# A change to a kernel

A Trainium2 kernel in raw Bass. Each change is traced through the code before it is run; then its result is given, and at the end why.

## The inputs

From the reference program:

~~~python
D_MODEL = 1024
BATCH = 1
SEQ = 256
DEPTH = 1
DEC_BATCH = 8
DEC_SEQ = 1
PAST_LEN = 2048
PAGE_SIZE = 128
N_MEM = 256
SB_HEADS = 8
SB_HEAD_DIM = 64
SB_WIDTH = SB_HEADS * SB_HEAD_DIM
SB_BLOCK = 128
SB_SCALE = SB_HEAD_DIM ** -0.5
SB_BIAS_INIT = -6.0
MEM_HEADS = 4
MEM_HEAD_DIM = 128
MEM_WIDTH = MEM_HEADS * MEM_HEAD_DIM
MEM_SCALE = MEM_HEAD_DIM ** -0.5
RW_HEADS = 8
RW_HEAD_DIM = 64
RW_WIDTH = RW_HEADS * RW_HEAD_DIM
DECAY_LORA = 64
AAA_LORA = 64
GATE_LORA = 128
RW_SPLITS = (RW_WIDTH, RW_WIDTH, RW_WIDTH, DECAY_LORA, AAA_LORA, GATE_LORA)
RW_SHIFT_WIDTH = sum(RW_SPLITS)
RW_GN_EPS = 64e-5
N_EXPERTS = 32
TOP_K = 4
D_FF = D_MODEL
SWIGLU_ALPHA = 1.702
SWIGLU_LIMIT = 7.0
MOE_BLOCK = 128
DN_ALPHA = (2 * DEPTH) ** 0.25
DN_BETA = (8 * DEPTH) ** -0.25
LN_EPS = 1e-5
IN_SPLITS = (SB_WIDTH, SB_WIDTH, SB_WIDTH, MEM_WIDTH, RW_SHIFT_WIDTH, D_MODEL, D_MODEL, D_MODEL)
IN_WIDTH = sum(IN_SPLITS)
kernel_name = 'stickbreak_rwkv7_memxattn_moe_deepnorm_step'
~~~

The reference program's inputs, by name, type and shape:

~~~text
x_prompt: float32 [1, 256, 1024]
x_sample: float32 [8, 1, 1024]
cache_sb_k: float32 [1, 160, 128, 8, 64]
cache_sb_v: float32 [1, 160, 128, 8, 64]
cache_mem_k: float32 [1, 8, 256, 4, 128]
cache_mem_v: float32 [1, 8, 256, 4, 128]
state_rw_shift: float32 [1, 8, 1792]
state_rw_wkv: float32 [1, 8, 8, 64, 64]
page_table: int32 [8, 16]
mem_prompt: float32 [1, 256, 1024]
w_in: float32 [1, 1024, 6912]
sb_bias: float32 [1, 8]
mu_rw: float32 [1, 1792]
w_decay0: float32 [1, 512]
w_decay2: float32 [1, 64, 512]
w_aaa0: float32 [1, 512]
w_aaa2: float32 [1, 64, 512]
w_gate2: float32 [1, 128, 512]
rw_k_k: float32 [1, 512]
rw_k_a: float32 [1, 512]
rw_r_k: float32 [1, 8, 64]
rw_gn_g: float32 [1, 512]
rw_gn_b: float32 [1, 512]
w_mem_kv: float32 [1, 1024, 1024]
w_sb_o: float32 [1, 512, 1024]
w_mem_o: float32 [1, 512, 1024]
w_rw_o: float32 [1, 512, 1024]
w_out: float32 [1, 1024, 1024]
ln1_g: float32 [1, 1024]
ln1_b: float32 [1, 1024]
w_router: float32 [1, 1024, 32]
b_router: float32 [1, 32]
w_gate_up: float32 [1, 32, 1024, 2048]
b_gate_up: float32 [1, 32, 2048]
w_down: float32 [1, 32, 1024, 1024]
b_down: float32 [1, 32, 1024]
ln2_g: float32 [1, 1024]
ln2_b: float32 [1, 1024]
~~~

## The kernel

This version passes the check below. Parts that the changes do not touch are left out, as marked.

~~~python
from contextlib import ExitStack
import numpy as np
import concourse.bass as bass
from concourse import mybir
F32 = mybir.dt.float32
I32 = mybir.dt.int32
ALU = mybir.AluOpType
ACT = mybir.ActivationFunctionType
AX = mybir.AxisListType
P = 128
D = 1024
KT = D // P
NP_TOK = 256
NB = 8
T = NP_TOK + NB
# ... lines 16 to 22 left out
RWT = 14
FT = 30
# ... lines 25 to 28 left out
SLOT = 4096
# ... lines 30 to 37 left out
DECAY = -float(np.exp(-0.5))
LIMIT = 7.0
SWA = 1.702
Q0, K0, V0, MQ0, RW0 = 0, 4, 8, 12, 16
# ... lines 42 to 59 left out
def ending_at(it, place):
    first, last = at_place(it, place)
    at, ends = 0, []
# ... lines 63 to 67 left out
def psum_plan():
    g = []
    add = lambda name, bank: g.append((name, bank))
# ... lines 71 to 97 left out
    for g4 in range(4):
# ... lines 99 to 101 left out
    for g4 in range(4):
        for hp in range(2):
            add(("cs", g4, hp), ((2, 4), (1, 0))[g4 % 2][hp])
    add("so_s", 5)
    for g4 in range(4):
# ... lines 107 to 118 stand in the diff
    add("so_sT", 2)
    add("mpTs", 4)
    for i in range(2):
        add(("mpv", i), (0, 6)[i])
    add("mo_s", 4)
# ... lines 124 to 130 stand in the diff
            turn += 1
    def grams(n):
        add(("tab",) + n, six[4])
        add(("tkv",) + n, six[5])
# ... lines 135 to 187 left out
class Chain:
    def __init__(self, eng, sem):
        self.eng, self.sem, self.at, self.n = eng, sem, 0, 0
    def __call__(self, ins):
        ins.then_inc(self.sem, 1)
        self.at = self.at + 1
        self.n += 1
        self.eng.wait_ge(self.sem, self.at)
def build(nc, A, O):
# ... lines 197 to 199 left out
    with ctx:
        def sb(name, shape, dt=F32):
            return ctx.enter_context(nc.sbuf_tensor(name, shape, dt))
        sems = {}
        def sem(name):
            if name not in sems:
                sems[name] = ctx.enter_context(nc.semaphore(name))
            return sems[name]
# ... lines 208 to 213 left out
        pT = proj[:, 0:FT * T].rearrange("p (f t) -> p f t", f=FT)
# ... lines 215 to 225 left out
        blk = sb("blk", [P, P])
# ... lines 227 to 230 left out
        scanm = sb("scan_keep", [P, NP_TOK])
        eps = sb("eps", [P, 2])
        pcol = sb("param_cols", [P, 42])
        shT = sb("shift_inT", [P, RWT, NB])
# ... lines 235 to 239 left out
        w_lora = sb("w_lora", [P, W5])
        w_gate2 = sb("w_gate2s", [P, W5])
# ... lines 242 to 246 left out
        def ar(off, *dims):
            n = int(np.prod(dims))
            assert off + n <= 19220
            v = arena[:, off:off + n]
            if len(dims) == 2:
                return v.rearrange("p (a b) -> p a b", a=dims[0])
            if len(dims) == 3:
                return v.rearrange("p (a b c) -> p a b c", a=dims[0], b=dims[1])
            return v
        ktok, vtok = ar(YB, 3, W5), ar(YB + 1536, 3, W5)
        mktok, mvtok = ar(YB + 3072, 2, W5), ar(YB + 4096, 2, W5)
        mkT = ar(YB + 5120, MH, NP_TOK)
        xr, memr = ar(0, 3, D), ar(3072, 2, D)
        shrow, prow = ar(7168, 1792), ar(8960, 128)
        same = [None] + [ar(9500 + 128 * i, P) for i in range(5)] + [blk[:]]
        sa_, sb_ = ar(0, 512), ar(512, 512)
# ... lines 263 to 272 stand in the diff
        orow = ar(12330, W5)
        LD, AA, KK, KM, GG, BON, T1, T2 = (ar(1056 * i, 4, T) for i in range(8))
        R0 = 8448
# ... lines 276 to 311 left out
        MU, DE0, AA0, KKp, KAp, RKp, GNG, GNB = 0, 14, 18, 22, 26, 30, 34, 38
# ... lines 313 to 317 left out
        def unit(name):
            at = page_place(name)
# ... lines 320 to 352 left out
        def take(eng, name):
            b, use = G.where[name]
            eng.wait_ge(full[b], use + 1)
            return bank[b]
        def gone(eng, name):
            b, use = G.where[name]
            eng.wait_ge(free[b], use + 1)
        def freed_by(name):
            return free[G.where[name][0]]
        kc = A["cache_sb_k"][0].rearrange("g p h d -> g p (h d)")
        vc = A["cache_sb_v"][0].rearrange("g p h d -> g p (h d)")
        def fetch_pages(eng, name, first, landed_sem):
# ... lines 365 to 367 left out
            src = kc if name[0] == "K" else vc
            for j in range(first, first + 2):
                at = 4 * name[1] + j
                page = eng.value_load(pages[0:1, at:at + 1], min_val=0, max_val=N_PAGES - 1)
                at_, c0 = page_place(name), 2048 * (page_place(name) % 2)
                eng.dma_start(ring[j:P:4, 2 + at_ // 2, c0:c0 + 2048], src[bass.ds(page, 1), :, :].rearrange("g (p t) n -> p (g t n)", t=4)).then_inc(
# ... lines 374 to 376 left out
        def load_columns(eng, name):
            if name[0] == "mkv":
                src, c0, w = mkv, 512 * name[1], 512
            else:
                c0 = 512 * name[1] if name[0] == "win" else GATE0 + 1024 * name[1] + 512 * name[2]
                src, w = win, min(512, GATE0 - c0) if name[0] == "win" else 512
            eng.dma_start(slot(name).rearrange("p (k n) -> p k n", k=KT)[:, :, 0:w], src[:, :, c0:c0 + w]).then_inc(
                landed[landed_count[name][0]], 16)
        col = lambda i: pcol[:, i:i + 1]
        block = ctx.enter_context(nc.Block())
        @block.sync
        def _(sp):
# ... lines 389 to 398 left out
            def load_cache(name):
                src = mkc if name[0] == "mK" else mvc
                for b in range(4):
                    sp.dma_start(slot(name).rearrange("p (b m n) -> p b m n", b=4, m=2)[:, b], src[:, 4 * name[1] + b]).then_inc(
                        landed[IN_SLOT[name]], 16)
            def load_rows(name):
                src = wo[name[1]] if name[0] == "wo" else wout[:, 4 * name[1]:4 * name[1] + 4, :]
                sp.dma_start(slot(name).rearrange("p (k n) -> p k n", k=4), src).then_inc(landed[IN_SLOT[name]], 16)
# ... lines 407 to 424 left out
            sp.dma_start(w_lora[0:64, :], A["w_decay2"][0]).then_inc(sem("lora_in"), 16)
            sp.dma_start(w_lora[64:128, :], A["w_aaa2"][0]).then_inc(sem("lora_in"), 16)
            sp.dma_start(w_gate2[:], A["w_gate2"][0]).then_inc(sem("lora_in"), 16)
# ... lines 428 to 439 left out
            for i in range(2):
                for u in (28 + 2 * i, 29 + 2 * i):
                    sp.wait_ge(*last_reader(("V", u)))
# ... lines 443 to 450 left out
            def pair_loads(p, it, first=False):
                for c in range(12):
# ... lines 453 to 459 left out
                    if j < 4:
                        src = wgu[bass.ds(e, 1), :, SLOT * j:SLOT * j + SLOT]
                    else:
                        src = wdn[bass.ds(e, 1), :, j - 4, :]
                    sp.dma_start(moe_slot[j], src.rearrange("e p n -> p (e n)")).then_inc(sem(f"expert{j}_landed"), 16)
# ... lines 465 to 473 left out
            for i, tt in enumerate(H1_ORDER):
                t0, rows = TOK[tt]
                dst = O["y_prompt"][0, t0:t0 + rows, :] if tt < 2 else O["y_sample"].rearrange("b s d -> (b s) d")
                for half in range(2):
                    c = slice(512 * half, 512 * half + 512)
                    sp.wait_ge(sem("y_ready"), 2 * i + half + 1)
                    sp.dma_start(dst[:, c], yacc[0:rows, tt, c]).then_inc(sem("y_out"), 16)
            sp.wait_ge(sem("y_out"), 96)
        @block.gpsimd
        def _(g):
# ... lines 484 to 491 left out
            g.sem_inc(sem("ident_ready"), 1)
            def second_half(name):
                fetch_pages(g, name, 2, f"pool_page{page_place(name)}_landed")
# ... lines 495 to 506 left out
            g.sem_inc(sem("tri_ready"), 1)
# ... lines 508 to 513 left out
            for i in range(6):
                lo = ident[:] if i == 0 else same[i]
                g.tensor_tensor(lev[i][:], same[i + 1], lo, ALU.subtract).then_inc(sem("masks"), 1)
# ... lines 517 to 541 left out
            for u in range(4, 10):
                second_half(("K", u))
            own_rows(m_page[:], 40, 0, SBH)
            for u in range(10, 16):
                second_half(("K", u))
            own_rows(m_mem[0], 36, 0, MH)
            for u in range(16, 22):
                second_half(("K", u))
            own_rows(m_mem[1], 36, 16, MH)
# ... lines 551 to 557 stand in the diff
            n_out = 0
            for tt in range(3):
                gone(g, ("kt", tt))
                gone(g, ("vt", tt))
            for nm, src in (("sb_k", ktok), ("sb_v", vtok)):
                out(O[nm + "_prompt"][0, 0].rearrange("(t p) h d -> p t (h d)", p=P), src[:, 0:2, :])
                out(O[nm + "_sample"][0].rearrange("b s h d -> b (s h d)"), src[0:NB, 2, :])
# ... lines 565 to 567 left out
            for j in range(4):
                gone(g, ("shift_out", j))
            out(O["mem_k"][0, 0].rearrange("(t p) h d -> p t (h d)", p=P), mktok)
            out(O["mem_v"][0, 0].rearrange("(t p) h d -> p t (h d)", p=P), mvtok)
# ... lines 572 to 581 stand in the diff
            def gated(br, tiles):
                g.wait_ge(sem("gates_ready"), br + 1)
                for dt in tiles:
                    gone(g, ("o", br, dt))
# ... lines 586 to 593 left out
            g.wait_ge(sem("kk_sq"), 1)
# ... lines 595 to 604 left out
            g.sem_inc(sem("arena_clear"), 1)
# ... lines 606 to 615 left out
            for dst, nm in ((lng, "ln1_g"), (lnb, "ln1_b"), (ln2g, "ln2_g"), (ln2b, "ln2_b")):
                g.dma_start(dst, A[nm][0].partition_broadcast(P)).then_inc(sem("ln_in"), 16)
# ... lines 618 to 622 left out
            for r in range(4):
                c0 = 1024 * (r // 2)
                g.dma_start(bup[NE * r:NE * r + NE, :], A["b_gate_up"][0][:, c0:c0 + 1024]).then_inc(sem("bias_in2"), 16)
# ... lines 626 to 629 left out
            g.sem_inc(sem("y_moved"), 1)
            g.wait_ge(sem("out_done"), 16 * n_out)
        @block.tensor
        def _(pe):
            opened = [0] * 8
            def start(name):
                b, use = G.where[name]
                assert opened[b] == use, name
                opened[b] += 1
                if use:
                    pe.wait_ge(free[b], use)
                return bank[b]
            def done(name, ins):
                ins.then_inc(full[G.where[name][0]], 1)
# ... lines 644 to 740 left out
            def branches(first, last):
                at = 0
                for name in beside():
                    kind, br, dt = name
                    n = KT if kind == "gate" else 4
                    lo, hi = max(first - at, 0), min(last - at, n)
                    at += n
                    if lo >= hi:
                        continue
                    b = start(name) if lo == 0 else bank[G.where[name][0]]
                    if kind == "gate":
                        arrived(pe, ("gate", br, dt // 4))
                        w = slot(("gate", br, dt // 4)).rearrange("p (k n) -> p k n", k=KT)[:, :, (dt % 4) * P:(dt % 4) * P + P]
                        src = xT
                    else:
                        arrived(pe, ("wo", br))
                        w = slot(("wo", br)).rearrange("p (k n) -> p k n", k=4)[:, :, dt * P:dt * P + P]
                        f0 = (Q0, MQ0)[br]
                        src = pT[:, f0:f0 + 4, :]
                    for k in range(lo, hi):
                        ins = mm(b[:, 0:T], w[:, k, :], src[:, k, :], k == 0, k == n - 1)
                    if hi == n:
                        done(name, ins)
# ... lines 764 to 805 left out
            def memory_turn(h):
                pe.wait_ge(sem("mp"), h + 1)
                b = start(("mpT", h))
                for mt in range(2):
                    for qt in range(2):
                        last = tr(b[:, 256 * mt + qt * P:256 * mt + qt * P + P], mp[:, qt, mt * P:mt * P + P])
                done(("mpT", h), last)
            def memory_values(h):
                gone(pe, ("mpT", h))
                b = start(("mo", h))
                for mt in range(2):
                    last = mm(b[:, 0:256], mvtok[:, mt, h * P:h * P + P], mpT[:, mt, :], mt == 0, mt == 1)
# ... lines 818 to 823 stand in the diff
            scores(2)
            scores(3)
            branches(0, 8)
            sample_values(1)
            branches(8, 12)
            sample_values(2)
            branches(12, 16)
            sample_values(3)
            branches(16, 20)
            sample_values(4)
            branches(20, 24)
# ... lines 835 to 863 left out
            branches(36, 40)
# ... lines 865 to 868 left out
            branches(40, 44)
            sample_values(16, 17)
            memory_values(0)
            branches(44, 48)
            sample_values(18)
            memory_scores(1)
# ... lines 875 to 880 stand in the diff
            memory_query(3)
            sample_values(21)
            memory_values(1)
            branches(52, 56)
            sample_values(22)
# ... lines 886 to 891 stand in the diff
            sample_values(24, 25)
            memory_values(2)
            memory_query(5)
            branches(60, 64)
            sample_values(26)
# ... lines 897 to 902 stand in the diff
            memory_values(3)
            memory_query(7)
            sample_values(30, 31)
            sample_sum(6)
            sample_sum(7)
            pe.wait_ge(sem("zm"), 1)
            b = start("mzT")
            for mt in range(2):
                last = tr(b[0:32, mt * P:mt * P + P], zm[:, mt, :])
# ... lines 912 to 923 left out
            pe.wait_ge(sem("mps"), 1)
# ... lines 925 to 930 left out
            for i in range(2):
# ... lines 932 to 934 left out
                for mt in range(2):
                    for q in range(4):
                        last = mm(b[32 * q:32 * q + 32, :], mpTs[:, mt, :], v[:, q, mt, :], mt == 0, mt == 1)
                done(("mpv", i), last)
            b = start("mo_s")
            for i in range(2):
                gone(pe, ("mpv", i))
# ... lines 942 to 976 stand in the diff
            pe.wait_ge(sem("s_new"), 1)
            for j in range(8):
                b = start(("so_out", j))
# ... lines 980 to 983 left out
            for hp in range(2):
                rows = slice(64 * hp, 64 * hp + 64)
# ... lines 986 to 998 left out
            def gram(n, nm, hp):
# ... lines 1000 to 1003 left out
                for i, lr in enumerate({"g1": ("BA", "AB"), "g2": ("BR", "KA"), "g3": ("KR",)}[nm]):
                    for tl in range(2):
                        c0 = 256 * i + P * tl
# ... lines 1007 to 1024 left out
            for it, n in enumerate(RW_PARTS):
# ... lines 1026 to 1064 left out
                for tl in range(2):
                    for hp in range(2):
                        u, c0 = 2 * hp + tl, 64 * (2 * tl + hp)
# ... lines 1068 to 1080 left out
                for tl in range(2):
                    for hp in range(2):
                        u, c0 = 2 * hp + tl, 64 * (2 * tl + hp)
# ... lines 1084 to 1338 left out
        def _(act):
            link = Chain(act, sem("act_chain"))
            def move(name, dst, src_of, func=ACT.Copy, **k):
                b = take(act, name)
                act.activation(dst, src_of(b), func, **k).then_inc(freed_by(name), 1)
            for k in range(0, KT, 2):
                move(("xT", k), xT[:, k, :], lambda b: b[:, 0:T])
            def exp_pages(i):
                act.wait_ge(sem("negabs_s"), i + 1)
                act.activation(sa_, sa_, ACT.Exp).then_inc(sem("exp_s"), 1)
            def log_pages(i):
                act.wait_ge(sem("exp_s"), i + 1)
                act.activation(sa_, sa_, ACT.Ln, bias=1.0).then_inc(sem("ln_s"), 1)
            def page_weights(i):
                act.wait_ge(sem("arg_s"), i + 1)
                act.activation(zs[:].rearrange("p b n h -> p (b n h)")[:, 512 * i:512 * i + 512], sa_, ACT.Exp).then_inc(sem("w_s"), 1)
# ... lines 1355 to 1384 left out
            def gate_sums(br, tiles):
                for dt in tiles:
                    move(("gate", br, dt), gate_at(dt), lambda b: b[:, 0:T])
            def gate_sigmoid(br):
                gone(act, ("gate", br, KT - 2))
                gone(act, ("gate", br, KT - 1))
                act.activation(gates, gates, ACT.Sigmoid).then_inc(sem("gates_ready"), 1)
# ... lines 1392 to 1395 left out
            def exp_scores(g4):
                act.wait_ge(sem("negabs_p"), g4 + 1)
                act.activation(nps[g4], nps[g4], ACT.Exp).then_inc(sem("exp_n"), 1)
            def log_scores(g4):
                act.wait_ge(sem("exp_n"), g4 + 1)
                act.activation(nps[g4], nps[g4], ACT.Ln, bias=1.0).then_inc(sem("ln_p"), 1)
            def weights(g4):
                act.wait_ge(sem("arg_p"), g4 + 1)
                act.activation(zps[g4], zps[g4], ACT.Exp).then_inc(sem("exp_p"), 1)
            def values(g4):
                move(("so", g4), pT[:, Q0 + g4, 0:256], lambda b: b[:, 0:256])
            def memory_weights(h):
                act.wait_ge(sem("mem_max"), h + 1)
                b = take(act, ("mz", h))
                for qt in range(2):
                    ins = act.activation(mp[:, qt, :], b[:, 256 * qt:256 * qt + 256], ACT.Exp, scale=MEM_SCALE,
                                         bias=mst[:, 2 + qt:3 + qt], accum_out=mst[:, 4 + qt:5 + qt])
                ins.then_inc(freed_by(("mz", h)), 1)
            def memory_turned(h):
                move(("mpT", h), mpT.rearrange("p a b -> p (a b)"), lambda b: b[:, :])
            def memory_values(h):
                move(("mo", h), pT[:, MQ0 + h, 0:256], lambda b: b[:, 0:256])
# ... lines 1418 to 1422 left out
            gate_sums(0, (0,))
# ... lines 1424 to 1426 left out
            gate_sums(0, (1, 2))
            page_weights(1)
            gate_sums(0, (3,))
            for g4 in range(4):
# ... lines 1431 to 1445 stand in the diff
            b = take(act, "mzT")
            act.activation(mps[0:32, :], b[0:32, 0:256], ACT.Exp, scale=MEM_SCALE, bias=mst[0:32, 8:9],
                           accum_out=mst[0:32, 9:10]).then_inc(freed_by("mzT"), 1)
            for dt in range(2):
                move(("o", 0, dt), mergedT[:, dt, :], lambda b: b[:, 0:T])
            move("mpTs", mpTs.rearrange("p a b -> p (a b)"), lambda b: b[:, 0:64])
# ... lines 1452 to 1454 left out
            move("mo_sT", pT[:, MQ0:MQ0 + 4, NP_TOK:T], lambda b: b[:, 0:32].rearrange("p (t b) -> p t b", t=4))
            gate_sigmoid(0)
            def beside_moves(it, place):
                for kind, br, dt in ending_at(it, place):
                    if kind == "o":
                        if dt >= 3:
                            act.wait_ge(sem("branch_summed"), KT + dt - 2)
                        move(("o", 1, dt), o_mem[dt % 3], lambda b: b[:, 0:T])
# ... lines 1463 to 1490 stand in the diff
            gate_sums(1, (6, 7))
            gate_sigmoid(1)
            for j in range(8):
                move(("so_out", j), SN[0:64, 4 * (j % 2):4 * (j % 2) + 4, j // 2, :],
                     lambda b: b[0:64, :].rearrange("p (i n) -> p i n", i=4))
            act.wait_ge(sem("hats"), 1)
            for hp in range(2):
                rows = slice(64 * hp, 64 * hp + 64)
                move(("ys", hp), T1[rows, :, 256:T], lambda b: b[rows, 0:32].rearrange("p (t b) -> p t b", t=4))
            act.wait_ge(sem("arena_clear"), 2)
            def deviations(tiles):
                for t in tiles:
                    move(("gv", t), T2[:, t, :], lambda b: b[:, 0:T], ACT.Sqrt, bias=eps[:, 0:1])
# ... lines 1504 to 1527 left out
            def norm_deviation(i):
# ... lines 1529 to 1531 left out
                src = (xres if i < 3 else yacc)
                link(act.activation(sq[0:rows, :], src[0:rows, tt, :], ACT.Square, bias=st_[0:rows, 8 * tt + 3:8 * tt + 4],
                                    accum_out=st_[0:rows, 8 * tt + 1:8 * tt + 2]))
                act.activation(st_[0:rows, 8 * tt + 2:8 * tt + 3], st_[0:rows, 8 * tt + 1:8 * tt + 2], ACT.Sqrt,
                               scale=1.0 / D, bias=eps[0:rows, 1:2]).then_inc(sem("deviation"), 1)
# ... lines 1537 to 1554 left out
            def pair(it, gathers, more=True):
                def gate(u):
                    act.wait_ge(sem("g_ready"), it * 4 + (u + 1))
                    act.activation(sg[u % 2], gb[u % 2], ACT.Sigmoid, scale=SWA).then_inc(sem("sg_ready"), 1)
# ... lines 1559 to 1581 left out
            act.sem_inc(sem("hT_ready"), 1)
# ... lines 1583 to 1596 left out
        def _(v):
            link = Chain(v, sem("dve_chain"))
            tt_, ts, stt = v.tensor_tensor, v.tensor_scalar, v.scalar_tensor_tensor
            def move(name, dst, src_of):
                b = take(v, name)
                v.tensor_copy(dst, src_of(b)).then_inc(freed_by(name), 1)
# ... lines 1603 to 1606 left out
            def page_scores(u):
# ... lines 1608 to 1615 left out
                if j == 3:
                    prod_.then_inc(freed_by(("qb", b_)), 1)
# ... lines 1618 to 1622 left out
            def page_logits(i):
# ... lines 1624 to 1629 left out
                stt(sa_, half_of(i), -1.0, half_of(i), ALU.mult, ALU.min).then_inc(sem("negabs_s"), 1)
# ... lines 1631 to 1646 left out
            def page_arguments(i):
                b = take(v, ("cs_s", i))
                by_token = lambda a: a.rearrange("p (a t h) -> p a t h", t=4, h=SBH)
                tt_(by_token(sa_), by_token(half_of(i)),
                    b[:, 0:P].rearrange("p (a h) -> p a h", h=SBH).unsqueeze(2).to_broadcast([P, 16, 4, SBH]),
                    ALU.subtract).then_inc(freed_by(("cs_s", i)), 1)
                gone(v, ("cs_s", i))
                v.sem_inc(sem("arg_s"), 1)
# ... lines 1655 to 1667 left out
            v.tensor_copy(psh[:], pT[:, RW0:FT, 255:T]).then_inc(sem("shift_cut"), 1)
            for u in range(29, 32):
                page_scores(u)
            def minus_size(g4):
                for hp in range(2):
                    gone(v, ("z", g4, hp))
                stt(nps[g4], zps[g4], -1.0, zps[g4], ALU.mult, ALU.min).then_inc(sem("negabs_p"), 1)
# ... lines 1675 to 1683 left out
            def less_later(g4):
                for hp in range(2):
                    b = take(v, ("cs", g4, hp))
                    tt_(zps[g4][:, hp, :], zps[g4][:, hp, :], b[:, 0:384], ALU.subtract).then_inc(freed_by(("cs", g4, hp)), 1)
                for hp in range(2):
                    gone(v, ("cs", g4, hp))
                ts(zps[g4], zps[g4], 0.0, None, ALU.min).then_inc(sem("arg_p"), 1)
# ... lines 1691 to 1693 left out
            def keep_own(bq):
# ... lines 1695 to 1697 left out
                tt_(pvm[bq % 2], b[:, :], m_page[:], ALU.mult).then_inc(freed_by(("pv", bq)), 1)
                gone(v, ("pv", bq))
                v.sem_inc(sem("pv_kept"), 1)
            def cached_scores(b_):
# ... lines 1702 to 1705 left out
                tt_(k, k, q[:, :].unsqueeze(1).to_broadcast([P, 2, W5]), ALU.mult).then_inc(freed_by(("mqb", b_)), 1)
# ... lines 1707 to 1712 left out
            def memory_max(h):
                b = take(v, ("mz", h))
                link(v.reduce_max(mst[:, 0:2], b[:, :].rearrange("p (a b) -> p a b", a=2), AX.X))
                ts(mst[:, 2:4], mst[:, 0:2], -MEM_SCALE, None, ALU.mult).then_inc(sem("mem_max"), 1)
            def memory_norm(h):
# ... lines 1718 to 1721 left out
                ins.then_inc(sem("mp"), 1)
# ... lines 1723 to 1728 left out
            v.wait_ge(sem("masks"), 7)
# ... lines 1730 to 1736 left out
            less_later(2)
            less_later(3)
            causal_weights(0)
            causal_weights(1)
# ... lines 1741 to 1764 stand in the diff
            v.wait_ge(sem("mk_used"), 2)
            v.sem_inc(sem("zm"), 1)
            b = take(v, "mzT")
            link(v.reduce_max(mst[0:32, 10:11], b[0:32, 0:256], AX.X))
            ts(mst[0:32, 8:9], mst[0:32, 10:11], -MEM_SCALE, None, ALU.mult).then_inc(sem("mem_max_s"), 1)
            gone(v, "mzT")
            link(v.reciprocal(mst[0:32, 11:12], mst[0:32, 9:10]))
            ts(mps[0:32, :], mps[0:32, :], mst[0:32, 11:12], None, ALU.mult).then_inc(sem("mps"), 1)
            v.wait_ge(*full_of("so_s"))
# ... lines 1774 to 1825 stand in the diff
            tt_(AA[:, :, pr], AA[:, :, pr], T1[:, :, pr], ALU.mult)
            tt_(KM[:, :, pr], KM[:, :, pr], T1[:, :, pr], ALU.mult)
            tt_(R[:, :, pr], R[:, :, pr], LD[:, :, pr], ALU.mult).then_inc(sem("hats"), 1)
            sv1 = lambda a, t: a[:, t, NP_TOK:T].unsqueeze(2).to_broadcast([P, NB, 64])
            for t in range(4):
                gone(v, ("st", t))
            for t in range(4):
                ins = tt_(S1[:, t], St[:, t], sv1(KK, t), ALU.mult)
# ... lines 1834 to 1837 left out
            for nm, coef, op in (("sa", AA, ALU.subtract), ("vb", KM, ALU.add)):
                for t in range(4):
                    b = take(v, (nm, t))
                    tt_(S1[:, t], b[:, :].rearrange("p (b v) -> p b v", b=NB), sv1(coef, t), ALU.mult).then_inc(freed_by((nm, t)), 1)
# ... lines 1842 to 1849 left out
            v.wait_ge(sem("arena_clear"), 2)
# ... lines 1851 to 1857 left out
            def first_blocks(it):
                n = RW_PARTS[it]
                for hp in range(2):
# ... lines 1861 to 1863 left out
                    tt_(Tm[:, u], part(b, 1), m2(m_lo), ALU.mult).then_inc(freed_by(("g1", hp) + n), 1)
# ... lines 1865 to 1870 left out
            def other_products(it):
                n = RW_PARTS[it]
                for hp in range(2):
# ... lines 1874 to 1876 left out
                    tt_(AK[:, u], part(b, 1), m2(m_up), ALU.mult).then_inc(freed_by(("g2", hp) + n), 1)
                for hp in range(2):
                    u = slice(2 * hp, 2 * hp + 2)
                    b = take(v, ("g3", hp) + n)
                    tt_(RKs[it % 2][:, u], part(b, 0), m2(m_upi), ALU.mult).then_inc(freed_by(("g3", hp) + n), 1)
            def centre(t):
                b = take(v, ("gm", t))
                tt_(T1[:, t, :], T1[:, t, :], b[:, 0:T], ALU.subtract).then_inc(freed_by(("gm", t)), 1)
                gone(v, ("gm", t))
                tt_(T2[:, t, :], T1[:, t, :], T1[:, t, :], ALU.mult).then_inc(sem("y_sq"), 1)
            def normed(tiles):
# ... lines 1888 to 1897 left out
                for t in tiles:
                    tt_(R[:, t, :], T1[:, t, :], GG[:, t, :], ALU.mult).then_inc(sem("rw_tile"), 1)
            first_blocks(0)
            for it, n in enumerate(RW_PARTS):
# ... lines 1902 to 1904 left out
                for lv in range(5):
                    if lv < 4:
                        next_level(it, lv + 1)
                        b = take(v, ("TX", lv) + n)
                        tt_(Tm, Tm, b[:, :].rearrange("p (a b) -> p a b", a=4), ALU.add).then_inc(freed_by(("TX", lv) + n), 1)
                        gone(v, ("TX", lv) + n)
                    b = take(v, ("XT", lv) + n)
                    tt_(Tt, Tt, b[:, :].rearrange("p (a b) -> p a b", a=4), ALU.add).then_inc(freed_by(("XT", lv) + n), 1)
# ... lines 1913 to 1919 left out
                def decay_state(cc):
                    c = 2 * tt + cc
                    b = take(v, ("dS", cc) + n)
                    tt_(tS, b[:, 0:256].rearrange("p (a b) -> p a b", a=2), Sb[c % 3][:, 2 * hh:2 * hh + 2, :],
                        ALU.add).then_inc(freed_by(("dS", cc) + n), 1)
# ... lines 1925 to 1927 left out
                for cc in range(2):
# ... lines 1929 to 1934 left out
                    tt_(Us.rearrange("p a b -> p (a b)")[rows], b[rows, 0:256], Zs.rearrange("p a b -> p (a b)")[rows],
                        ALU.add).then_inc(freed_by(("U", cc) + n), 1)
# ... lines 1937 to 1946 left out
            for dt in range(KT):
                b = take(v, ("o", 2, dt))
                tt_(gate_at(dt), b[:, 0:T], gate_at(dt), ALU.mult).then_inc(freed_by(("o", 2, dt)), 1)
                gone(v, ("o", 2, dt))
                link(tt_(mergedT[:, dt, :], mergedT[:, dt, :], gate_at(dt), ALU.add))
            v.sem_inc(sem("merged"), 1)
            stat_of = lambda tt, j: st_[0:TOK[tt][1], 8 * tt + j:8 * tt + j + 1]
            def norm_mean(tt, halves):
                if halves == 2:
                    ts(stat_of(tt, 3), stat_of(tt, 0), stat_of(tt, 5), -1.0 / D, ALU.add, ALU.mult).then_inc(sem("mean"), 1)
                else:
                    ts(stat_of(tt, 3), stat_of(tt, 0), -1.0 / D, None, ALU.mult).then_inc(sem("mean"), 1)
            natural = lambda a: a.rearrange("r (p k) -> r p k", k=KT)
            def norm_apply(x, tt, i, g_, b_, ready):
# ... lines 1961 to 1964 left out
                if i % 3:
                    v.wait_ge(sem(ready), (i % 3) * (1 if i < 3 else 2))
# ... lines 1967 to 1969 left out
                if i < 3:
                    stt(h1[0:rows, tt, :].rearrange("r (k p) -> r p k", k=KT), natural(u), s(4), natural(b_[0:rows, :]),
                        ALU.mult, ALU.add).then_inc(sem(ready), 1)
# ... lines 1973 to 2141 left out
    arrays, ins = {}, {}
# ... lines 2143 to 2145 left out
        ins[name] = nc.dram_tensor(f"in_{name}", a.shape, mybir.dt.from_np(a.dtype), kind="ExternalInput").ap()
# ... lines 2147 to 2150 left out
~~~

## The check

Each version is built for the chip and then run in the instruction-level simulator with its race detector on. The run must end, and the outputs must be finite and agree with the reference within bounds. A version can fail by a data race, a semaphore race, a deadlock, NaN or inf, wrong values, a read of memory that it has not written, or a refusal by the build. The simulator fills memory that was never written with NaN and refuses most reads of bytes that still belong to an earlier tile.

## Change 1, to the kernel above

~~~diff
--- before.py
+++ after.py
@@ -107,12 +107,18 @@
         add(("so", g4), (2, 4, 1, 0)[g4])
     for b in range(NB):
         add(("pv", b), 6 + b % 2)
+    after_gate = {5: ("dec", "aaa", "gr"), 6: ("kn",), 7: ("bon",)}
     for i, name in enumerate(beside()):
         add(name, 3 if i < KT else (3, 7)[i % 2])
+        if i in after_gate:
+            add(("mo", i - 5), 4)
+            for nm in after_gate[i]:
+                for t in range(4):
+                    add((nm, t), (3, 4)[t % 2])
+    add(("mo", 3), 4)
     for h in range(MH):
         add(("mz", h), 1)
         add(("mpT", h), 2)
-        add(("mo", h), 4)
     for b in range(NB):
         add(("mqb", b), 0)
     add("mzT", 1)
@@ -124,7 +130,7 @@
     add("mo_sT", 2)
     six = (0, 1, 2, 4, 5, 6)
     turn = 0
-    for nm, n in (("dec", 4), ("aaa", 4), ("gr", 4), ("kn", 4), ("bon", 4), ("st", 4), ("sa", 4), ("vb", 4),
+    for nm, n in (("st", 4), ("sa", 4), ("vb", 4),
                   ("so_out", 8), ("ys", 2)):
         for t in range(n):
             add((nm, t), six[turn % 6])
@@ -263,10 +269,10 @@
         spx = ar(1024, 4, PAGES // 4, SBH)
         in_order, turned_ge, later = ar(5200, P), ar(5400, P), ar(12880, P)
         zps, nps = ([ar((3072, 4608, 6144, 1536)[g] + 768 * i, 2, 384) for g in range(4)] for i in range(2))
-        mp = ar(0, 2, NP_TOK)
-        mpT = ar(512, 2, NP_TOK)
-        mst = ar(1024, 16)
-        zm, mps, mpTs = ar(1040, 2, 32), ar(1104, NP_TOK), ar(1360, 2, 32)
+        mp = ar(8448, 2, NP_TOK)
+        mpT = ar(8960, 2, NP_TOK)
+        mst = ar(9472, 16)
+        zm, mps, mpTs = ar(9488, 2, 32), ar(9552, NP_TOK), ar(9808, 2, 32)
         shout = ar(7680, 1792)
         m_mem = [ar(10200 + 512 * i, W5) for i in range(2)]
         pvm = [ar(11300 + 512 * i, W5) for i in range(2)]
@@ -551,7 +557,7 @@
             g.sem_inc(sem("masks"), 1)
             for u in range(22, 32):
                 second_half(("K", u))
-            for u in range(12):
+            for u in range(6):
                 second_half(("V", u))
             def out(dst, src):
                 g.dma_start(dst, src).then_inc(sem("out_done"), 16)
@@ -572,10 +578,12 @@
             out(O["shift_prompt"][0], shout[0:1, :])
             out(O["shift_sample"][0], shout[1:9, :])
             n_out += 8
-            for u in range(12, 32):
+            for u in range(6, 12):
                 second_half(("V", u))
             g.wait_ge(sem("out_done"), 16 * n_out)
             g.sem_inc(sem("arena_clear"), 1)
+            for u in range(12, 32):
+                second_half(("V", u))
             g.wait_ge(sem("rw_clear"), 1)
             g.dma_start(SN[0:64].rearrange("v b t (hp k) -> v (b t hp) k", hp=2),
                         A["state_rw_wkv"][0].rearrange("b h v k -> v (b h) k")).then_inc(sem("state_in"), 16)
@@ -818,6 +826,21 @@
                 done(("mo", h), last)
             def memory_query(bq):
                 q_broadcast(("mqb", bq), MQ0, NP_TOK + bq)
+            def low_rank():
+                pe.wait_ge(sem("lora_in"), 48)
+                pe.wait_ge(sem("lora_act"), 2)
+                for nm, rows in (("dec", slice(0, 64)), ("aaa", slice(64, 128))):
+                    for t in range(4):
+                        b = start((nm, t))
+                        done((nm, t), mm(b[:, 0:T], w_lora[rows, t * P:t * P + P], pT[rows, 28, :], True, True))
+                for t in range(4):
+                    b = start(("gr", t))
+                    done(("gr", t), mm(b[:, 0:T], w_gate2[:, t * P:t * P + P], pT[:, 29, :], True, True))
+            def over_heads(nm, src, ready, mat=blk):
+                pe.wait_ge(sem(ready), 1)
+                for t in range(4):
+                    b = start((nm, t))
+                    done((nm, t), mm(b[:, 0:src.shape[2]], mat[:], src[:, t, :], True, True))
             scores(0)
             scores(1)
             sample_values(0)
@@ -875,6 +898,7 @@
             memory_query(2)
             sample_values(19)
             sample_sum(3)
+            low_rank()
             memory_turn(1)
             branches(48, 52)
             sample_values(20)
@@ -886,6 +910,8 @@
             memory_scores(2)
             sample_values(23)
             sample_sum(4)
+            pe.wait_ge(sem("masks"), 7)
+            over_heads("kn", T1, "kk_sq")
             memory_turn(2)
             memory_query(4)
             branches(56, 60)
@@ -897,6 +923,7 @@
             memory_scores(3)
             sample_values(27)
             sample_sum(5)
+            over_heads("bon", T1, "rk_prod")
             memory_turn(3)
             memory_query(6)
             sample_values(28, 29)
@@ -942,35 +969,19 @@
                 last = mm(b[0:NB, :], pick4[:, 4 - 4 * i:12 - 4 * i], pvm[i], i == 0, i == 1)
             done("mo_s", last)
             row_to_features("mo_sT", "mo_s")
-            pe.wait_ge(sem("lora_in"), 48)
-            pe.wait_ge(sem("lora_act"), 2)
-            for nm, rows in (("dec", slice(0, 64)), ("aaa", slice(64, 128))):
-                for t in range(4):
-                    b = start((nm, t))
-                    done((nm, t), mm(b[:, 0:T], w_lora[rows, t * P:t * P + P], pT[rows, 28, :], True, True))
-            for t in range(4):
-                b = start(("gr", t))
-                done(("gr", t), mm(b[:, 0:T], w_gate2[:, t * P:t * P + P], pT[:, 29, :], True, True))
-            def over_heads(nm, src, ready, mat=blk):
-                pe.wait_ge(sem(ready), 1)
-                for t in range(4):
-                    b = start((nm, t))
-                    done((nm, t), mm(b[:, 0:src.shape[2]], mat[:], src[:, t, :], True, True))
-            pe.wait_ge(sem("masks"), 7)
-            over_heads("kn", T1, "kk_sq")
-            branches(80, 128)
-            over_heads("bon", T1, "rk_prod")
-            branches(128, 144)
+            branches(80, 112)
             pe.wait_ge(sem("state_in"), 16)
             for t in range(4):
                 b = start(("st", t))
                 for bq in range(NB):
                     last = tr(b[:, 64 * bq:64 * bq + 64], SN[0:64, bq, t, :], 64)
                 done(("st", t), last)
-            branches(144, 160)
+            branches(112, 136)
             flat = lambda a: a.rearrange("p t b v -> p t (b v)")
             over_heads("sa", flat(S1), "s_kk")
+            branches(136, 148)
             over_heads("vb", flat(S2), "s_v")
+            branches(148, 160)
             for h in range(MH):
                 gone(pe, ("mo", h))
             gone(pe, "mo_sT")
@@ -1431,15 +1442,41 @@
                 weights(g4)
             for g4 in range(4):
                 values(g4)
+            act.wait_ge(sem("arena_clear"), 1)
             memory_weights(0)
             gate_sums(0, (4,))
-            for h in range(3):
-                memory_turned(h)
-                memory_values(h)
-                gate_sums(0, (5 + h,))
-                memory_weights(h + 1)
+            memory_turned(0)
+            memory_values(0)
+            gate_sums(0, (5,))
+            memory_weights(1)
+            act.wait_ge(sem("mixed"), 1)
+            act.activation(pT[0:64, 28, :], pT[0:64, 28, :], ACT.Tanh).then_inc(sem("lora_act"), 1)
+            act.activation(pT[:, 29, :], pT[:, 29, :], ACT.Sigmoid).then_inc(sem("lora_act"), 1)
+            for t in range(4):
+                move(("dec", t), LD[:, t, :], lambda b: b[:, 0:T], ACT.Sigmoid, bias=col(DE0 + t))
+            for t in range(4):
+                move(("aaa", t), AA[:, t, :], lambda b: b[:, 0:T], ACT.Sigmoid, bias=col(AA0 + t))
+            for t in range(4):
+                move(("gr", t), GG[:, t, :], lambda b: b[:, 0:T])
+            memory_turned(1)
+            memory_values(1)
+            gate_sums(0, (6,))
+            memory_weights(2)
+            for t in range(4):
+                move(("kn", t), T2[:, t, :], lambda b: b[:, 0:T], ACT.Sqrt)
+            memory_turned(2)
+            memory_values(2)
+            gate_sums(0, (7,))
+            memory_weights(3)
             memory_turned(3)
             memory_values(3)
+            act.wait_ge(sem("cum"), 1)
+            act.activation(T2[:, :, 0:256], T2[:, :, 0:256], ACT.Exp, scale=DECAY)
+            act.activation(LD[:, :, 256:T], LD[:, :, 256:T], ACT.Exp, scale=DECAY)
+            act.activation(LD[:, :, 0:256], T1[:, :, 0:256], ACT.Exp, scale=DECAY).then_inc(sem("act_chain"), 1)
+            link.at = link.at + 1
+            act.wait_ge(sem("act_chain"), link.at)
+            act.activation(T1[:, :, 0:256], T1[:, :, 0:256], ACT.Exp, scale=-DECAY).then_inc(sem("decays"), 1)
             move("so_s", orow[0:NB, :], lambda b: b[0:NB, :])
             move("so_sT", pT[:, Q0:Q0 + 4, NP_TOK:T], lambda b: b[:, 0:32].rearrange("p (t b) -> p t b", t=4))
             act.wait_ge(sem("mem_max_s"), 1)
@@ -1463,28 +1500,10 @@
                     else:
                         act.wait_ge(sem("branch_summed"), 2 * KT)
                         gate_sums(2, (dt,))
-            act.wait_ge(sem("mixed"), 1)
-            act.activation(pT[0:64, 28, :], pT[0:64, 28, :], ACT.Tanh).then_inc(sem("lora_act"), 1)
-            act.activation(pT[:, 29, :], pT[:, 29, :], ACT.Sigmoid).then_inc(sem("lora_act"), 1)
-            for t in range(4):
-                move(("dec", t), LD[:, t, :], lambda b: b[:, 0:T], ACT.Sigmoid, bias=col(DE0 + t))
-            for t in range(4):
-                move(("aaa", t), AA[:, t, :], lambda b: b[:, 0:T], ACT.Sigmoid, bias=col(AA0 + t))
-            for t in range(4):
-                move(("gr", t), GG[:, t, :], lambda b: b[:, 0:T])
-            for t in range(4):
-                move(("kn", t), T2[:, t, :], lambda b: b[:, 0:T], ACT.Sqrt)
             for dt in range(4, KT):
                 move(("o", 0, dt), mergedT[:, dt, :], lambda b: b[:, 0:T])
             act.wait_ge(sem("branch_summed"), 8)
             gate_sums(1, range(4))
-            act.wait_ge(sem("cum"), 1)
-            act.activation(T2[:, :, 0:256], T2[:, :, 0:256], ACT.Exp, scale=DECAY)
-            act.activation(LD[:, :, 256:T], LD[:, :, 256:T], ACT.Exp, scale=DECAY)
-            act.activation(LD[:, :, 0:256], T1[:, :, 0:256], ACT.Exp, scale=DECAY).then_inc(sem("act_chain"), 1)
-            link.at = link.at + 1
-            act.wait_ge(sem("act_chain"), link.at)
-            act.activation(T1[:, :, 0:256], T1[:, :, 0:256], ACT.Exp, scale=-DECAY).then_inc(sem("decays"), 1)
             gate_sums(1, (4, 5))
             for t in range(4):
                 move(("st", t), St[:, t].rearrange("p b v -> p (b v)"), lambda b: b[:, :])
@@ -1741,24 +1760,72 @@
             keep_own(2)
             causal_weights(2)
             causal_weights(3)
+            R, Kx, Vx = pT[:, RW0:RW0 + 4, :], pT[:, 20:24, :], pT[:, 24:28, :]
+            def mix(g0):
+                n = min(4, RWT - g0)
+                p = pT[:, RW0 + g0:RW0 + g0 + n, :]
+                d = T1[:, 0:n, :]
+                tt_(d[:, :, 1:256], p[:, :, 0:255], p[:, :, 1:256], ALU.subtract)
+                ts(d[:, :, 0:1], p[:, :, 0:1], -1.0, None, ALU.mult)
+                link(tt_(d[:, :, 256:T], shT[:, g0:g0 + n, :], p[:, :, 256:T], ALU.subtract))
+                for i in range(n):
+                    ins = stt(p[:, i, :], d[:, i, :], col(MU + g0 + i), p[:, i, :], ALU.mult, ALU.add)
+                link(ins)
+            def per_tile(dst, src, c0, op=ALU.mult, op1=None, s2=None):
+                for t in range(4):
+                    if op1 is None:
+                        ins = ts(dst[:, t, :], src[:, t, :], col(c0 + t), None, op)
+                    else:
+                        ins = ts(dst[:, t, :], src[:, t, :], s2, col(c0 + t), op, op1)
+                return ins
             memory_max(0)
             cached_scores(0)
             memory_norm(0)
+            gone(v, "shift_in")
+            for g4 in range(4):
+                gone(v, ("so", g4))
+            mix(12)
+            v.sem_inc(sem("mixed"), 1)
             keep_own(3)
             cached_scores(1)
             memory_max(1)
+            mix(4)
             cached_scores(2)
             memory_norm(1)
+            mix(0)
             keep_own(4)
+            mix(8)
             cached_scores(3)
+            link(per_tile(KK, Kx, KKp))
+            tt_(T1, KK, KK, ALU.mult).then_inc(sem("kk_sq"), 1)
             memory_max(2)
             memory_norm(2)
             keep_own(5)
+            for t in range(4):
+                gone(v, ("kn", t))
+            link(ts(T2, T2, 1e-12, None, ALU.max))
+            link(v.reciprocal(T2, T2))
+            link(tt_(KK, KK, T2, ALU.mult))
+            for t in range(4):
+                gone(v, ("aaa", t))
+            link(per_tile(T2, AA, KAp, ALU.add, ALU.mult, -1.0))
+            link(stt(KM, T2, 1.0, Kx, ALU.add, ALU.mult))
+            link(tt_(T1, R, KM, ALU.mult))
+            per_tile(T1, T1, RKp).then_inc(sem("rk_prod"), 1)
             cached_scores(4)
             cached_scores(5)
             memory_max(3)
             memory_norm(3)
             keep_own(6)
+            for t in range(4):
+                b = take(v, ("bon", t))
+                tt_(BON[:, t, :], b[:, 0:T], Vx[:, t, :], ALU.mult).then_inc(freed_by(("bon", t)), 1)
+            link(tt_(AA, KK, AA, ALU.mult))
+            for t in range(4):
+                gone(v, ("dec", t))
+                ins = v.tensor_tensor_scan(T1[:, t, 0:256], scanm[:], LD[:, t, 0:256], 0.0, ALU.mult, ALU.add)
+            link(ins)
+            tt_(T2[:, :, 0:256], T1[:, :, 0:256], LD[:, :, 0:256], ALU.subtract).then_inc(sem("cum"), 1)
             cached_scores(6)
             cached_scores(7)
             keep_own(7)
@@ -1774,52 +1841,9 @@
             for i in range(2):
                 b = take(v, ("mpv", i))
                 tt_(pvm[i], b[:, :], m_mem[i], ALU.mult).then_inc(freed_by(("mpv", i)), 1)
-            gone(v, "shift_in")
             v.wait_ge(*full_of("mo_sT"))
             v.wait_ge(sem("arena_clear"), 1)
             v.sem_inc(sem("rw_clear"), 1)
-            for g0 in (12, 4, 0, 8):
-                n = min(4, RWT - g0)
-                p = pT[:, RW0 + g0:RW0 + g0 + n, :]
-                d = T1[:, 0:n, :]
-                tt_(d[:, :, 1:256], p[:, :, 0:255], p[:, :, 1:256], ALU.subtract)
-                ts(d[:, :, 0:1], p[:, :, 0:1], -1.0, None, ALU.mult)
-                link(tt_(d[:, :, 256:T], shT[:, g0:g0 + n, :], p[:, :, 256:T], ALU.subtract))
-                for i in range(n):
-                    ins = stt(p[:, i, :], d[:, i, :], col(MU + g0 + i), p[:, i, :], ALU.mult, ALU.add)
-                link(ins)
-                if g0 == 12:
-                    v.sem_inc(sem("mixed"), 1)
-            R, Kx, Vx = pT[:, RW0:RW0 + 4, :], pT[:, 20:24, :], pT[:, 24:28, :]
-            def per_tile(dst, src, c0, op=ALU.mult, op1=None, s2=None):
-                for t in range(4):
-                    if op1 is None:
-                        ins = ts(dst[:, t, :], src[:, t, :], col(c0 + t), None, op)
-                    else:
-                        ins = ts(dst[:, t, :], src[:, t, :], s2, col(c0 + t), op, op1)
-                return ins
-            link(per_tile(KK, Kx, KKp))
-            tt_(T1, KK, KK, ALU.mult).then_inc(sem("kk_sq"), 1)
-            for t in range(4):
-                gone(v, ("kn", t))
-            link(ts(T2, T2, 1e-12, None, ALU.max))
-            link(v.reciprocal(T2, T2))
-            link(tt_(KK, KK, T2, ALU.mult))
-            for t in range(4):
-                gone(v, ("aaa", t))
-            link(per_tile(T2, AA, KAp, ALU.add, ALU.mult, -1.0))
-            link(stt(KM, T2, 1.0, Kx, ALU.add, ALU.mult))
-            link(tt_(T1, R, KM, ALU.mult))
-            per_tile(T1, T1, RKp).then_inc(sem("rk_prod"), 1)
-            for t in range(4):
-                b = take(v, ("bon", t))
-                tt_(BON[:, t, :], b[:, 0:T], Vx[:, t, :], ALU.mult).then_inc(freed_by(("bon", t)), 1)
-            link(tt_(AA, KK, AA, ALU.mult))
-            v.wait_ge(sem("masks"), 7)
-            for t in range(4):
-                ins = v.tensor_tensor_scan(T1[:, t, 0:256], scanm[:], LD[:, t, 0:256], 0.0, ALU.mult, ALU.add)
-            link(ins)
-            tt_(T2[:, :, 0:256], T1[:, :, 0:256], LD[:, :, 0:256], ALU.subtract).then_inc(sem("cum"), 1)
             v.wait_ge(sem("decays"), 1)
             pr = slice(0, 256)
             stt(KK[:, :, pr], KK[:, :, pr], -1.0, T2[:, :, pr], ALU.mult, ALU.mult)
~~~

### Trace

1. Diff, hunk by hunk.
 - `psum_plan`: after beside indices 5, 6 and 7, adds `mo` 0, 1 and 2 (bank 4) and the groups dec/aaa/gr, kn and bon on banks (3,4). `mo` 3 follows. The `six` rotation now begins at `st`.
 - Arena: `mp` 8448, `mpT` 8960, `mst` 9472, `zm` 9488, `mps` 9552, `mpTs` 9808.
 - gpsimd: V halves 6..31 move behind the outputs, and V 12..31 behind `arena_clear`.
 - PE: `low_rank`, kn and bon move between the sample and memory steps. Later pieces become 80-112, `st`, 112-136, `sa`, 136-148, `vb`, 148-160.
 - ACT: `arena_clear` wait, the lora functions, dec/aaa/gr/kn moves and decays move earlier.
 - Vector: mixing, KK, KM, BON and the scan move among the memory steps.

2. PSUM order in banks 3 and 4. `branches(44,48)` closes gate 0/5 (units 40..48) and `memory_values(0)` has issued. `low_rank` follows, then gate 0/6, mo 1, kn, gate 0/7, mo 2, bon, mo 3. This is the plan's order in each bank, so `assert opened[b] == use` holds there. The shorter `six` list keeps the PE order st, sa, vb.

3. Do the new arena places overlap live data? T2 ends at 7392+1056 = 8448, where `mp` starts. `shout` covers 7680..9472, and `mst` starts at 9472. ACT's write of `mp` follows `act.wait_ge(sem("arena_clear"), 1)`, which comes after `out_done`. `same[1]` starts at 9500 under `zm`. Vector has already passed `v.wait_ge(sem("masks"), 7)`, and `mps` is written after `mem_max_s`. The writer of `zm` is left out. On the printed lines no clash appears.

4. Early T1, KK and LD. T1 (6336..7392) covers zps/nps 2. Vector first executes `gone(v, ("so", g4))` for all four, so PE has read the weights. `gone(v, "shift_in")` precedes the read of `shT`. `LD` covers `sa_`, whose last reader, `page_weights(1)`, is earlier on ACT and shown complete by ACT's own waits for the `so` groups, which come through `exp_p` and `w_p`. ACT's T2 write over `shout` follows the same `arena_clear` wait. `scanm` lost the nearby masks wait, but line 723 waits for 7 earlier on Vector.

5. Can the first interleaving block? For `low_rank`, Vector signals `mixed` before `memory_max(1)`. ACT's `memory_weights(1)` gets that maximum, then runs Tanh and Sigmoid and drains dec, aaa and gr. Gate 5 and mo 0 were drained before, so banks 3 and 4 are free. The place of the `lora_in` loads relative to the V loads on sync is left out.

6. For kn, `kk_sq` needs mqb 3, which `memory_query(3)` issued before. ACT reaches the kn moves after `memory_weights(2)`, whose maximum Vector issues right after `kk_sq`. For bon, the third start in bank 3 needs bon 0 freed. Vector reaches it after `memory_norm(3)` and `keep_own(6)`; PE has already issued `memory_scores(3)` and `sample_values(27)`. This part progresses.

7. `cum` and the decays: Vector has taken all bon groups before the scan writes T1, and `gone(dec)` covers LD. ACT overwrites LD only after `cum`, then waits on its chain before overwriting T1. These accesses are ordered.

8. Now the later branch pieces, with unit numbers. `n = KT if kind == "gate" else 4` gives gate 0 units 0..64. The body of `beside()` is left out, but ACT fixes what follows: `o` 0 moves, a wait for `branch_summed` 8, then `gate_sums(1, ...)`. `beside_moves` handles only `o` 1 and gate 2. Eight `o` 0 names take 64..96 and gate 1 takes 96..160, which matches the total of 160 before the recurrence. Gate (1,dt) therefore occupies 96+8dt .. 104+8dt. Gate (1,4) is 128..136 and gate (1,5) is 136..144, index 21, bank 7.

9. What does PE need at `st`? After `branches(80,112)` gates (1,0) and (1,1) are issued. `st` uses banks 0, 1, 2 and 4, one group each, and needs only `state_in` and the prior owners. `rw_clear` comes after `mo_sT`, which PE issued earlier, so PE passes. `branches(112,136)` then finishes gates (1,2), (1,3) and (1,4); ACT drains them by `gate_sums(1, range(4))` and the first half of `gate_sums(1, (4, 5))`.

10. What does PE need next? `over_heads("sa", flat(S1), "s_kk")` begins with `pe.wait_ge(sem(ready), 1)`. S1 is made by Vector at `tt_(S1[:, t], St[:, t], sv1(KK, t), ALU.mult)`, after `gone(v, ("st", t))` for all four t. The exact `s_kk` increment is in lines left out, but it reports this S1, which cannot exist before those waits.

11. Who frees `st`? ACT, with `move(("st", t), St[:, t]...)`, printed directly after `gate_sums(1, (4, 5))`. The second trip of that call runs `take(act, ("gate", 1, 5))`, a wait on `full[7]` for gate (1,5)'s own completion. PE signals that through `done(name, ins)` only when `hi == n`, at unit 144. In the new order unit 144 lies in `branches(136, 148)`, behind `sa`.

12. Could something else satisfy one of these waits? `full[7]` is raised only by `done` of bank 7 groups, and the next one on PE is gate (1,5). `free` for `st` comes only from ACT. The cycle is PE at `s_kk`, Vector at `gone(st)`, ACT at `take(gate 1,5)`, then PE's unissued units. In the old order `branches(80, 128)` and `branches(128, 144)` preceded `st`, so gate (1,5) was complete and ACT reached the moves. The matmul queue cannot help: the Trainium skill's TensorE page says MATMULs start and complete in program order, with only LDWEIGHTS pulled ahead.

13. Weighing: steps 3 to 7 show no printed race or unwritten read. The cycle of steps 8 to 12 does not depend on timing. The only inferred link is the beside order, which the totals and ACT's drain order support. The forecast is that PE, Vector and ACT stop around the `sa` products, before any recurrence work.

Verdict before the run: it deadlocks (chance of passing: 4 in 100).

### Result

The version deadlocked.

~~~text
DeadlockException: Deadlock detected!
simulate(): machine quiescent with 12 timeline(s) still parked — deadlock:
  Core 0: DVE waits for ACT, ACT waits for PE, PE waits for DVE.
  The program has branches, so an instruction said to be still to come may never run.
  Core 0: DVE is stuck at I-8910 (EventSemaphore, just before kernel.py:1857): bank0_free (Sem108) is 28 and must be >= 29. ACT I-7965 (Activation, kernel.py:1354) would add 1, but comes 1 instruction after I-7963, where ACT is stuck; 39 more instructions would add to it.
  Core 0: ACT is stuck at I-7963 (Activation, kernel.py:1354): bank7_full (Sem107) is 15 and must be >= 16. PE I-5683 (Matmult, kernel.py:652) would add 1, but comes 13 instructions after I-5666, where PE is stuck; 14 more instructions would add to it.
  Core 0: PE is stuck at I-5666 (EventSemaphore, jus
~~~

## Trying a fix

Steps 8 to 12 found it: PE at I-5666 is the `s_kk` wait, ACT's `bank7_full` 15 of 16 is gate (1,5), and DVE's `bank0_free` 28 of 29 is `st` 0. A repair must issue unit 143 before `sa`; moving the piece boundary keeps ACT's order.

~~~diff
--- before.py
+++ after.py
@@ -977,8 +977,8 @@
                     last = tr(b[:, 64 * bq:64 * bq + 64], SN[0:64, bq, t, :], 64)
                 done(("st", t), last)
-            branches(112, 136)
+            branches(112, 144)
             flat = lambda a: a.rearrange("p t b v -> p t (b v)")
             over_heads("sa", flat(S1), "s_kk")
-            branches(136, 148)
+            branches(144, 148)
             over_heads("vb", flat(S2), "s_v")
             branches(148, 160)
~~~

Gate (1,5) now closes before PE waits on `s_kk`, so ACT can drain it, move `st` and let Vector make S1. Gates (1,6) and (1,7) still follow `sa`, but ACT wants them only after the `st` moves. Units 144 to 160 are each issued once, and the bank order is unchanged. The main risk is a fault in the recurrence, which the stop hid, or in lines left out, such as the work behind the earlier `kk_sq`. Chance of passing: 83 in 100.

The patched version passed the check.

The run confirms that the stop is gone and that no second fault shows in the simulator; the patched version was not run on a chip. The patch cures the cycle. It gives up the place of eight products of gate (1,5) between `sa` and `vb`; the other regrouping stays. The try names `s_kk` as a fact, but the printed part of the message gives only "PE waits for DVE" and stops before PE's semaphore, and the line that raises `s_kk` is left out. The try's "A repair must issue unit 143 before `sa`" is too strong: by the printed order, ACT's `st` loop put before `gate_sums(1, (4, 5))` would break the same cycle.

## Why change 1 failed

The rule comes from the code: an in-order engine must not wait on work that depends on a group which the same engine finishes issuing only after that wait. Before the change, `branches(80, 128)` and `branches(128, 144)` stood before `st`.

A chip would hang too (not run): the waits are real semaphores, and MATMULs start and complete in program order.

The trace in hindsight. The forecast was right, and steps 8 to 12 decided it. Step 1, "V halves 6..31 move behind the outputs": V 12..31 already stood behind them; only 6..11 newly do, while 12..31 newly follow `arena_clear`. Step 1 also lists ACT's `arena_clear` wait among what moves earlier; the wait for 1 is added, not moved. Step 4, "line 723": Vector's wait for `masks` 7 stands at line 1729. Step 6, "third start in bank 3": `bon` 2 is the third `bon` start but the second of them in bank 3; it still needs `bon` 0 freed. Step 11, "at unit 144": 144 is the end of the range, and the last product of gate (1,5) is unit 143. Step 13 calls the beside order "the only inferred link", but step 10 had inferred the `s_kk` increment too. None of these changes the finding. Step 8 inferred the body of `beside()`, which bank 7 in the message supports; step 10 inferred the `s_kk` increment, which "PE waits for DVE" supports. Steps 3 and 5 left the `zm` writer and the `lora_in` load order open. The patched version leaves those places unchanged and passed the check. The trace named no second fault.

To carry over. When matmul pieces are regrouped around a product that depends on another engine's drain, convert the unit ranges to group names and confirm that every group drained ahead of the needed one in the consumer's order is completed before the producer's wait.
